# A change to a kernel

A Trainium2 kernel in Tile. Each change is traced through the code before it is run; then its result is given, and at the end why.

## The inputs

From the reference program:

~~~python
D_MODEL = 1024
BATCH = 1
SEQ = 2048
DEPTH = 1
DEC_BATCH = 8
DEC_SEQ = 4
PAST_LEN = 16384
PAGE_SIZE = 128
MIX_WIDTH = D_MODEL
SSM_WIDTH = MIX_WIDTH // 2
SSM_GROUP = 16
SSM_GROUPS = SSM_WIDTH // SSM_GROUP
SSM_STATE = 64
RET_WIDTH = MIX_WIDTH - SSM_WIDTH
RET_HEADS = 4
RET_HEAD_DIM = RET_WIDTH // RET_HEADS
RET_CHUNK = 128
ROPE_BASE = 10000.0
MEM_LEN = 256
MEM_HEADS = 4
MEM_HEAD_DIM = D_MODEL // MEM_HEADS
D_FF = 4 * D_MODEL
PROJ_WIDTH = SSM_WIDTH + 4 * RET_WIDTH
EPS = 1e-6
DT_MIN = 1e-3
DT_MAX = 1e-1
kernel_name = "hymba_s5_retnet_memxattn_step"
F32 = jnp.float32
~~~

The reference program's inputs, by name, type and shape:

~~~text
x_prompt: float32 [1, 2048, 1024]
x_sample: float32 [8, 4, 1024]
mem_prompt: float32 [1, 256, 1024]
state_s5_re: float32 [1, 8, 32, 64]
state_s5_im: float32 [1, 8, 32, 64]
state_ret: float32 [1, 8, 4, 128, 128]
cache_mem_k: float32 [1, 8, 256, 4, 256]
cache_mem_v: float32 [1, 8, 256, 4, 256]
g_mix: float32 [1, 1024]
w_in: float32 [1, 1024, 2560]
lam_re: float32 [1, 32, 64]
lam_im: float32 [1, 32, 64]
log_dt: float32 [1, 32]
b_re: float32 [1, 32, 64, 16]
b_im: float32 [1, 32, 64, 16]
c_re: float32 [1, 32, 16, 64]
c_im: float32 [1, 32, 16, 64]
d_skip: float32 [1, 512]
w_glu: float32 [1, 512, 512]
ret_gn: float32 [1, 512]
w_out: float32 [1, 1024, 1024]
g_xattn: float32 [1, 1024]
g_mem: float32 [1, 1024]
w_mq: float32 [1, 1024, 1024]
w_mk: float32 [1, 1024, 1024]
w_mv: float32 [1, 1024, 1024]
w_mo: float32 [1, 1024, 1024]
g_mlp: float32 [1, 1024]
w_up: float32 [1, 1024, 4096]
w_down: float32 [1, 4096, 1024]
g_final: float32 [1024]
~~~

## The kernel

This version passes the check below. Parts that the changes do not touch are left out, as marked.

~~~python
from collections import deque
from contextlib import ExitStack
import numpy as np
import concourse.bass as bass
import concourse.tile as tile
from concourse import mybir
from concourse._compat import with_exitstack
F32 = mybir.dt.float32
F32R = mybir.dt.float32r
I32 = mybir.dt.int32
AF = mybir.ActivationFunctionType
ALU = mybir.AluOpType
PSUM = bass.MemoryType.PSUM
DRAM = bass.MemoryType.DRAM
P = 128
# ... lines 16 to 18 left out
NB = 8
NTOK = SEQ + NS
BT = 512
NBLK = SEQ // BT
SB = 1
TM_ = BT + NS
KT = D // P
HEADS = 4
# ... lines 27 to 29 left out
NL = 8
NX = 14
NW = 3
AHEAD = 2
# ... lines 34 to 39 stand in the diff
    "e_dn": 2, "e_dn1": 1, "e_gl": 0, "e_wq": 1, "e_wq1": 1, "e_wo": 0, "e_wo1": 2, "e_mk": 1, "e_mk1": 0,
    "e_mv": 0, "e_mv1": 1, "x_s1": 1, "x_s2": 1, "x_s3": 2, "x_s4": 1, "x_s5": 0, "x_s6": 1, "x_s7": 2, "x_s8": 0,
    "x_s9": 2, "x_sa": 1, "x_g1": 2, "x_g2": 2, "x_cs": 1, "x_ro": 1, "x_zs": 2, "x_ma": 0, "x_r2": 2, "x_r3": 1,
    "x_qm": 1, "x_pm": 2, "x_qs": 2, "x_vm": 1, "x_p1": 0, "x_p2": 0, "x_t1": 2, "x_t2": 2, "x_t3": 1, "x_sq": 2,
    "x_rq": 1, "x_sr": 2, "lo": 0, "l_mk": 0, "l_mv": 0, "l_wq": 0, "l_wo": 0, "l_q": 0, "l_k": 0, "l_g": 1,
    "l_o": 0, "l_o1": 5, "l_mo": 2, "l_mo1": 1, "l_up": 5, "l_dn": 0, "l_s0": 0, "l_s1": 2, "l_s2": 0, "l_s3": 4,
    "l_gl": 0, "n_cl": 21, "n_fa": 2, "n_u": 4, "n_g": 4, "ml1": 2350, "ml2": -1050, "ld1": -1150, "sc1": -550,
    "sb1": 300, "sb2": 650, "sb3": 200, "sb4": 700, "sb5": -350, "sb7": 150, "sb8": 400, "sg1": 350, "sg2": 300,
    "sw1": 500, "re2": 300, "re3": 400, "re4": -600, "re5": 550, "rs2": 950, "rs3": 100, "rs4": -550, "rs5": 200,
# ... lines 49 to 55 stand in the diff
        self.raw = self.hl = self.lo = self.again = self.into = None
        self.tag = tag
        self.keep = False
class Side:
    def __init__(self, gen, wake):
        self.gen, self.wake, self.last, self.done = gen, wake, 0.0, False
class Model:
    RATE = {"V": (65.0, 1.042), "A": (80.0, 0.834), "G": (140.0, 2.11)}
    def __init__(self):
        self.free = dict(V=0.0, A=0.0, G=0.0, SP=0.0, DMA=0.0)
        self.bufs, self.rings, self.last, self.table = {}, {}, 0.0, None
    def name(self, tile, ring, bufs):
        self.bufs[tile.name] = dict(w={}, r={}, prev=None, ring=(self.rings.setdefault(ring, []), bufs))
        return tile
    def where(self, ap):
        dims = [tuple(d) for d in ap.ap]
        p0 = p1 = 0
        lo = ap.offset
        if ap.space != DRAM:
            row, n = dims.pop(0)
            if row:
                p0, lo = divmod(lo, row)
            p1 = p0 + n
        dims = sorted((abs(s), n) for s, n in dims if n > 1)
        w = 1 + sum((n - 1) * s for s, n in dims[:-1])
        s, n = dims[-1] if dims else (1, 1)
        return p0, p1, lo, lo + (n - 1) * s + w, s, w
    @staticmethod
    def meet(x, y):
        if x[1] and (x[1] <= y[0] or y[1] <= x[0]) or x[3] <= y[2] or y[3] <= x[2]:
            return False
        if x[4] == y[4] and x[5] <= x[4] and y[5] <= y[4]:
            d = (y[2] - x[2]) % x[4]
            return d < x[5] or x[4] - d < y[5]
        return True
    def buf(self, ap):
        d = self.bufs.setdefault(ap.name, dict(w={}, r={}, prev=None, ring=None))
        if d["ring"] is not None:
            ring, bufs = d["ring"]
            d["prev"] = ring[-bufs] if len(ring) >= bufs else None
            ring.append(ap.name)
            d["ring"] = None
        return d
    @staticmethod
    def lag(a, b):
        if a == "DMA":
            return 950.0
        if b == "DMA":
            return 1200.0
        if "PE" in (a, b):
            return 0.0 if a == b else 210.0
        return 90.0 if a == "G" else 140.0
    def after(self, eng, outs, ins, look=False):
# ... lines 109 to 135 left out
    def done(self, eng, name, outs, ins, func=None):
# ... lines 137 to 151 left out
        self.free[eng] = end
        self.last = max(self.last, end)
        self.note(eng, outs, ins, end)
class Engine:
    def __init__(self, model, eng, key):
        self.model, self.eng, self.key = model, eng, key
    def __getattr__(self, name):
        f = getattr(self.eng, name)
        def call(*args, **kw):
            outs = [x for x in ([kw["out"]] if "out" in kw else list(args[:1])) + [kw.get("accum_out")] if x is not None]
            ins = [x for x in list(args[0 if "out" in kw else 1:]) + [v for k, v in kw.items() if k not in ("out", "accum_out")]
                   if isinstance(x, bass.AP)]
            self.model.done(self.key, name, outs, ins, args[2] if name == "activation" else None)
            return f(*args, **kw)
        return call
class Either:
    def __init__(self, model, engines, key):
        self.model, self.engines, self.key = model, engines, key
    def __getattr__(self, name):
        def call(*args, **kw):
            i = SET[self.key]
            if i == 2:
                out = kw["out"] if "out" in kw else args[0]
                ins = [x for x in list(args[1:]) + [kw.get("in0"), kw.get("in1")] if isinstance(x, bass.AP)]
                n = int(np.prod(out.shape[1:]))
                when = []
                for e in self.engines:
                    c, r = Model.RATE[e.key]
                    when.append(max(self.model.free[e.key], self.model.after(e.key, [out], ins, True)) + c + r * n)
                i = int(when[1] < when[0])
            return getattr(self.engines[i], name)(*args, **kw)
        return call
class Pool:
    def __init__(self, model, pool, name):
        self.model, self.pool, self.key = model, pool, name
# ... lines 187 to 192 stand in the diff
    def spawn(self, gen, *aps):
        s = Side(gen, max(self.clock, self.model.ready(*aps)))
        self.sides.append(s)
        return s
    def resume(self, s):
        last, self.model.last = self.model.last, 0.0
        try:
            x = next(s.gen)
            s.last = self.model.last + (SET[x] if isinstance(x, str) else 200)
            if x is None or isinstance(x, str):
                s.wake = max(self.clock, s.last)
            elif isinstance(x, list):
                s.wake = max(self.clock, self.model.ready(*x))
            else:
                s.wake = max(s.wake, self.clock) + x
        except StopIteration:
            s.done = True
# ... lines 210 to 215 stand in the diff
        while True:
            due = [s for s in self.sides if s.wake <= self.clock]
            if not due:
                return
            self.resume(min(due, key=lambda s: s.wake))
    def join(self, s):
        self.until(lambda: s.done)
    def until(self, cond):
        while not cond():
            self.resume(min(self.sides, key=lambda x: x.wake))
    def finish(self, todo):
        for u in todo:
            if u.lo is not None:
# ... lines 229 to 270 left out
def tile_decoder_step(ctx: ExitStack, tc: tile.TileContext, ins: dict, outs: dict):
    nc = tc.nc
    model = Model()
    V, A, G, SY = (Engine(model, e, k) for e, k in ((nc.vector, "V"), (nc.scalar, "A"), (nc.gpsimd, "G"), (nc.sync, "SP")))
    T = nc.tensor
    def E(key):
        return Either(model, (V, G), key)
    def lasting(name, **kw):
        return Pool(model, ctx.enter_context(tc.tile_pool(name=name, bufs=1, **kw)), name)
    const, wpool, dram, com, psum = (lasting("const"), lasting("wpool"), lasting("dram", space=DRAM), lasting("com"),
# ... lines 281 to 309 left out
    V.tensor_scalar(gnh, ret_gn, 0.5, None, op0=ALU.mult)
# ... lines 311 to 313 left out
    cat_d = dram.tile([KT, P, NTOK], F32, tag="cat_d", name="cat_d")
    rs_d = dram.tile([NBLK, BT], F32, tag="rs_d", name="rs_d")
    q_d = dram.tile([4, P, 1024], F32, tag="q_d", name="q_d")
    pm_d = dram.tile([4, P, 1536], F32, tag="pm_d", name="pm_d")
# ... lines 318 to 323 stand in the diff
    def dense(name="dn"):
        return psum.tile([P, 512], F32, tag="dn", name=name, bufs=4)
    def aux(name="ax"):
        return psum.tile([P, 512], F32, tag="ra", name=name, bufs=2)
    side, held = ["sa"], {"zps": False}
    def aux2(name="ay"):
        side[0] = "sa" if held["zps"] else {"sa": "sb", "sb": "sa"}[side[0]]
        return psum.tile([P, 512], F32, tag=side[0], name=name)
    def xin():
        return com.tile([P, TM_], F32, tag="x", name="x", bufs=3)
    def act():
        return com.tile([P, 2, TM_], F32R, tag="act", name="act", bufs=NA)
    def zact():
# ... lines 337 to 342 stand in the diff
                SY.dma_start(raw[:, i * n:(i + 1) * n].rearrange("p (a b) -> p a b", a=s.shape[1]), s)
        else:
            SY.dma_start(raw, src)
        return raw
    def split_unit(raw, eng, pool=None, tag="whl", bufs=NW):
        hl = (pool or wpool).tile([P, 2, 1024], F32R, tag=tag, name=tag, bufs=bufs)
        A.activation(hl[:, 0, :], raw, AF.Copy)
        def lo():
            e = eng or min((V, G), key=lambda e: max(model.free[e.key], model.ready(hl)) + 1024 * Model.RATE[e.key][1])
# ... lines 352 to 358 stand in the diff
        m = lhsT.shape[1]
        if lhsT.dtype == F32R:
            c = max(0.4217 * n, 107.0 if m > 64 else 56.0)
# ... lines 362 to 368 stand in the diff
    def split_first(dst, src, scale=None):
        A.activation(dst[:, 0], src, AF.Copy, scale=1.0 if scale is None else scale)
    def split_rest(dst, src, scale=None):
        h = dst[:, 0].bitcast(F32)
        if scale is None:
            (V if src.space == PSUM else E("x_sr")).tensor_tensor(out=dst[:, 1], in0=src, in1=h, op=ALU.subtract)
        else:
            V.scalar_tensor_tensor(out=dst[:, 1], in0=src, scalar=scale, in1=h, op0=ALU.mult, op1=ALU.subtract)
    def split(dst, src, scale=None):
        split_first(dst, src, scale)
        split_rest(dst, src, scale)
# ... lines 380 to 383 left out
        V.tensor_tensor(out=t, in0=y, in1=y, op=ALU.mult)
        V.scalar_tensor_tensor(out=t, in0=t, scalar=-0.1875, in1=x, op0=ALU.mult, op1=ALU.mult)
        V.scalar_tensor_tensor(out=y, in0=t, scalar=0.5625, in1=y, op0=ALU.add, op1=ALU.mult)
        V.tensor_tensor(out=t, in0=y, in1=y, op=ALU.mult)
        V.scalar_tensor_tensor(out=t, in0=t, scalar=1.0 / 0.140625, in1=x, op0=ALU.mult, op1=ALU.mult)
        V.scalar_tensor_tensor(out=t, in0=t, scalar=-10.0 / 3.0, in1=t, op0=ALU.add, op1=ALU.mult)
        V.scalar_tensor_tensor(out=y, in0=t, scalar=5.0, in1=y, op0=ALU.add, op1=ALU.mult)
# ... lines 391 to 403 left out
    def stats(pool, acc, cols, eps_tag):
        n = len(cols)
        st = aux("st")
        ms = pool.tile([P, n], F32, tag=eps_tag + "ms", name="ms")
        full = [i for i, c in enumerate(cols) if c[1] == P]
        part = [i for i, c in enumerate(cols) if c[1] < P]
# ... lines 410 to 423 left out
    def spread(dst, rs, t, last=None, row=None):
        nt = min(t, BT) // P
        b = aux("sp")
        if row is not None:
            W = [8, 4, P]
# ... lines 429 to 447 left out
    def s5_setup(sp):
        cnt = [0]
        def st(shape=(P, 16), tag=None, dt=F32, bufs=1):
# ... lines 451 to 468 left out
        mul, add, sub = ALU.mult, ALU.add, ALU.subtract
# ... lines 470 to 516 left out
        bufs = []
# ... lines 518 to 594 left out
        tt(a, b_, add, out=a)
# ... lines 596 to 647 left out
        def products(out, n, x, y, tab, neg):
# ... lines 649 to 652 left out
            t1, t2, t3, t4 = (st((P, 4, 5, 16), f"cb{i}")[:, :, :n] for i in range(4))
# ... lines 654 to 697 left out
    def all_tables(jt, fhf, fl, hpi):
        W = [P, 4, 129]
        jb = jt.unsqueeze(1).to_broadcast(W)
        for b in range(4):
            by = lambda f: f[:, 4 * b:4 * b + 4].unsqueeze(2).to_broadcast(W)
# ... lines 703 to 723 left out
    def ve(key):
        return (V, G, None)[int(SET[key])]
# ... lines 726 to 733 left out
    def pt(name, shape, tag, bufs=1, dt=F32):
        return pool[name].tile(list(shape), dt, tag=tag, name=tag, bufs=bufs)
    def call(f):
        return Item(f)
# ... lines 738 to 740 left out
    def fm_item(src, view, acts, t, done, nk=KT, eng=None, order=None, tag="lo"):
        def fn(hl):
            for i, w in enumerate(view(hl)):
                out = []
                yield from fm(w, acts() if callable(acts) else acts, t, out, nk, order)
                done(i, out)
                yield
        return Item(fn, src, eng, tag=tag)
    def one(hl):
# ... lines 750 to 754 left out
    M = {}
# ... lines 756 to 789 left out
    def mem_items():
# ... lines 791 to 797 left out
        def kv(which, o):
            def done(i, out):
                ps = out[0][0]
                def ev():
                    od.join(M["ld"])
                    sg = mk((P, TM_), "wst")[:, :MEM]
                    V.tensor_tensor(out=sg, in0=ps[:, :MEM], in1=M["rb"], op=ALU.mult)
                    SY.dma_start(outs[f"m{which}T"][o], sg)
                    t = mk((P, 2, MEM), f"{which}t").bitcast(F32R)
                    split_first(t, sg)
                    split_rest(t, sg)
                    T_[which].append(t)
                M.setdefault("ev", []).append(ev)
                if which == "v" or o:
                    for e in M["ev"]:
                        e()
                    M["ev"].clear()
            return fm_item(ins[f"w_m{which}"][o], one, acts, MEM, done, eng=ve(f"e_m{which}1" if o % 2 else f"e_m{which}"), tag="l_m" + which)
        def query(h, u):
            def fn(hl):
                w = hl.rearrange("p s (d k c) -> p s d k c", d=2, k=4)
                for half in range(2):
                    ps = dense()
                    for j in range(2):
                        for d in range(2):
                            for i, (a, b) in enumerate(PASSES):
                                mm(ps[:, j * MEM:(j + 1) * MEM], w[:, a, d, 2 * half + j, :], T_["k"][2 * h + d][:, b],
                                   start=(d == 0 and i == 0), stop=(d == 1 and i == 2))
                        yield
                    sg = mk((P, TM_), "wst")[:, :512]
                    A.activation(sg, ps, AF.Copy)
                    SY.dma_start(wq_d[h, u, :, half * 512:(half + 1) * 512], sg)
            return Item(fn, ins["w_mqT"][h, u], ve("e_wq1" if u else "e_wq"), tag="l_wq")
        def output(h, u):
            def fn(hl):
                w = hl.rearrange("p s (e c) -> p s e c", e=2)
                for m in range(2):
                    ps = dense()
                    for e in range(2):
                        for i, (a, b) in enumerate(PASSES):
                            mm(ps, T_["v"][2 * h + e][:, a, m * P:(m + 1) * P], w[:, b, e, :],
                               start=(e == 0 and i == 0), stop=(e == 1 and i == 2))
                    yield
                    sg = mk((P, TM_), "wst")[:, :512]
                    A.activation(sg, ps, AF.Copy)
                    SY.dma_start(wo_d[h, u].rearrange("p (o m c) -> p m o c", o=4, m=2)[:, m],
                                 sg.rearrange("p (o c) -> p o c", o=4))
# ... lines 845 to 862 left out
        return com.tile([P, TM_], F32, tag="acc", name="acc")
    def mk(shape, tag, bufs=1, dt=F32):
# ... lines 865 to 868 left out
    def mb(shape, tag, bufs=1, dt=F32):
# ... lines 870 to 880 left out
    def mix_take(B, k, x, rest=None):
# ... lines 882 to 893 left out
        else:
            sq = mk((P, TM_), "tmp", 3)
# ... lines 896 to 912 left out
    def mix_scale(B):
        t, c0, acc = B["t"], B["c0"], B["acc"]
# ... lines 915 to 931 left out
    def first_load(B, units, side):
        B["acts"], xs, raws, hls, half = [], [], [], [], 512
        def weight(kk):
            raw = wpool.tile([P, 1024], F32, tag="raw", name="raw", bufs=3)
# ... lines 936 to 939 left out
        def part(kk, i, lo):
# ... lines 941 to 982 left out
    def tok_major(B, which, lhs, done, eng, feed):
        st = {}
        t, sample = B["t"], B["sample"]
        for kk in range(4):
            def fn(hl, kk=kk):
# ... lines 988 to 1012 left out
    def proj_v(B):
        def done(js, ps, pe):
# ... lines 1015 to 1037 left out
    def proj_u(B, nxt):
        def done(js, ps, pe):
# ... lines 1040 to 1045 left out
            for j in js:
                src = ps[j].rearrange("p (q c) -> p q c", q=16)
# ... lines 1048 to 1060 left out
    def s5_chain(B):
# ... lines 1062 to 1089 left out
        if B["sample"]:
# ... lines 1091 to 1094 left out
            W = [NS, 4, 4, 32]
# ... lines 1096 to 1099 left out
                    V.tensor_tensor(out=ue, in0=B["us"][:, 4 * be:4 * be + 4].unsqueeze(2).to_broadcast(W),
                                    in1=stm.unsqueeze(1).unsqueeze(3).to_broadcast(W), op=ALU.mult)
# ... lines 1102 to 1110 left out
        for be in range(4):
# ... lines 1112 to 1115 left out
    def s5_batch(B, be, mats, nxt):
# ... lines 1117 to 1128 left out
        V.tensor_tensor(out=A_, in0=vr, in1=co1, op=ALU.mult)
        V.tensor_tensor(out=B_, in0=vi, in1=si1, op=ALU.mult)
        E("x_s1").tensor_tensor(out=A_, in0=A_, in1=B_, op=ALU.add)
        V.tensor_tensor(out=C_, in0=vr, in1=si1, op=ALU.mult)
        yield "sb1"
        V.tensor_tensor(out=B_, in0=vi, in1=co1, op=ALU.mult)
        E("x_s2").tensor_tensor(out=B_, in0=B_, in1=C_, op=ALU.subtract)
        Y = [mb((P, 4, 129), "Yr"), mb((P, 4, 129), "Yi")]
        for i, src in ((0, A_), (1, B_)):
            E("x_s3").tensor_copy(Y[i][:, :, 0], car[i][:, 4 * be:4 * be + 4])
        yield "sb2"
        for i, src in ((0, A_), (1, B_)):
# ... lines 1141 to 1162 left out
        py = aux2("py")
# ... lines 1164 to 1173 left out
        if sample:
# ... lines 1175 to 1184 left out
            t1, t2 = tmp[:, 0], tmp[:, 1]
# ... lines 1186 to 1219 left out
        A.activation(gl, y, AF.Square, scale=4.0)
# ... lines 1221 to 1223 left out
        A.activation(gl, gl, AF.Tanh, scale=4.0 * 0.7978845608028654)
        yield "sg2"
        V.scalar_tensor_tensor(out=gl, in0=gl, scalar=1.0, in1=y, op0=ALU.add, op1=ALU.mult)
# ... lines 1227 to 1231 left out
    def head_items(B, h):
        t = B["t"]
        H = {}
        def rope(i):
            def done(_, out):
# ... lines 1237 to 1243 left out
                t2 = mk((P, TM_), "tmp", 3)
# ... lines 1245 to 1273 left out
    def retention(B, h, H, last):
        while any(not s.done for s in last):
# ... lines 1276 to 1278 left out
        hc = slice(h * P, (h + 1) * P)
# ... lines 1280 to 1288 left out
        V.tensor_tensor(out=scs, in0=psc.rearrange("p (a b) -> p a b", a=4),
                        in1=rmask[:, h, :].unsqueeze(1).to_broadcast([P, 4, P]), op=ALU.mult)
# ... lines 1291 to 1295 left out
        prev = [S[h]] + [Sv[:, c, :] for c in range(3)]
# ... lines 1297 to 1306 left out
        V.scalar_tensor_tensor(out=S[h], in0=prev[3], scalar=gc, in1=pkv[:, cs[3]], op0=ALU.mult, op1=ALU.add)
# ... lines 1308 to 1313 left out
        ve = mk((P, 4), "ve")
# ... lines 1315 to 1329 left out
        V.scalar_tensor_tensor(out=sg[:, :BT], in0=pt_, scalar=gnh[:, h:h + 1], in1=gate[:, :BT],
                               op0=ALU.mult, op1=ALU.mult)
# ... lines 1332 to 1337 left out
            G.tensor_copy(B["keep"][:, h, i], x[:, BT:B["t"]])
            if i == 2:
                B["kept"] = h + 1
    def ret_sample(B):
        vs, keep, c0 = B["vs"], B["keep"], B["c0"]
        for h in range(HEADS):
            hc = slice(h * P, (h + 1) * P)
# ... lines 1345 to 1402 left out
    def glu_items(B):
        t, c0 = B["t"], B["c0"]
        yield Item(None, side=lambda: B["s5"])
        for u in range(2):
            def done(oo, out, u=u):
                o_ = 2 * u + oo
                z = B["z"][o_]
                zs = mb((P, TM_), "gl")
                E("x_zs").tensor_tensor(out=zs[:, :t], in0=z[:, 0, :t].bitcast(F32), in1=z[:, 1, :t].bitcast(F32),
                                op=ALU.add)
                sg = mk((P, TM_), "stage", 2)
                th = mk((P, TM_), "tmp", 3)
                for ps, o, n in out:
                    A.activation(th[:, o:o + n], ps[:, :n], AF.Tanh)
                V.scalar_tensor_tensor(out=sg[:, :t].rearrange("p (c a) -> p a c", a=4),
                                       in0=th[:, :t].rearrange("p (a c) -> p a c", a=4), scalar=1.0,
                                       in1=zs[:, :t].rearrange("p (a c) -> p a c", a=4),
                                       op0=ALU.add, op1=ALU.mult)
                SY.dma_start(cat_d[o_, :, c0:c0 + t], sg[:, :t])
# ... lines 1422 to 1434 left out
        for B in blk:
# ... lines 1436 to 1458 left out
        yield Item(None, side=lambda: rets[-1])
# ... lines 1460 to 1490 left out
    def rk(shape, tag, bufs=1, dt=F32):
        return pt("rest", shape, tag, bufs, dt)
    def actl():
        return rk((P, 2, TM_), "actl", NL, F32R)
    def squares(B, o, t, lo=0):
        x, c = B["x"][o], slice(lo, t)
        if o == 0:
            if lo == 0:
                B["acc"] = shared_acc()
            A.activation(B["acc"][:, c], x[:, c], AF.Square)
        elif lo:
            if o > 1:
                V.tensor_tensor(out=B["acc"][:, c], in0=B["acc"][:, c], in1=B["sq"][:, c], op=ALU.add)
            B["sq"] = rk((P, TM_), "relu", 2)
            A.activation(B["sq"][:, c], x[:, c], AF.Square)
        else:
            sq = rk((P, TM_), "relu", 2) if "rest" in pool else xin()
            A.activation(sq[:, c], x[:, c], AF.Square)
            E("x_rq").tensor_tensor(out=B["acc"][:, c], in0=B["acc"][:, c], in1=sq[:, c], op=ALU.add)
    def rest_stats(B, tag, t):
        cols = tok_cols(B["acc"], t)
        if t > BT:
            cols.append((B["acc"][:, BT:t], NS))
        return stats(pool["rest"], B["acc"], cols, tag)
    def add_to(x, out):
        for ps, lo, n in out:
# ... lines 1517 to 1522 left out
    def normed(B, o, gain, hs, t):
        B["lo"].append(normed_split(B, o, gain, hs, t))
        squares(B, o, t)
# ... lines 1526 to 1553 left out
    def late_norm(B, n=KT):
        lo = [normed_split(B, j, g_xat, B["hs"], B["t"]) for j in B["late"][:n]]
# ... lines 1556 to 1565 left out
    def out_items(B):
# ... lines 1567 to 1569 left out
        yield Item(None, side=lambda: B["cl"])
        if B["b"] == 0:
            yield call(lambda: x_load(B, range(KT)))
        for o in range(KT):
            def done(_, out, o=o):
# ... lines 1575 to 1591 left out
    def score_items(B, h):
        keep = []
# ... lines 1594 to 1596 left out
        def both(hl):
            ws = keep + [hl.rearrange("p s (k m) -> p s k m", k=4)]
# ... lines 1599 to 1616 left out
        first.keep = h == 2 or h == (0 if B["b"] else 1)
# ... lines 1618 to 1632 left out
        V.scalar_tensor_tensor(out=nb[:, pr], in0=mx[:, pr], scalar=-1.0, in1=sc[:, pr],
                               op0=ALU.mult, op1=ALU.mult)
# ... lines 1635 to 1672 left out
    def sample_items():
# ... lines 1674 to 1677 left out
        def wide_unit(name, half, kk, lhs, after):
            def fn(hl):
                w = hl.rearrange("p s (k c) -> p s k c", k=2)
                for k2 in range(2):
                    for b in range(2):
                        mm(Z["ps"][:2 * NS], lhs(2 * kk + k2), w[:, b, k2, :],
                           start=(kk + k2 + b == 0), stop=(kk == 3 and k2 + b == 2))
                yield
                if kk == 3:
                    od.spawn(after(half, Z), Z["ps"])
            return Item(fn, ins[name][half, kk], V)
        def unit(h, part, bb):
            def fn(hl):
                if part and bb == 0 and h + 1 < HEADS:
                    od.spawn(sample_prep(h + 1, Z))
                ps = Z["ps"][:2 * NS, part * MEM:(part + 1) * MEM]
                lhs = Z["pmk" if part else "qm"]
                w = hl.rearrange("p s (b d m) -> p s b d m", b=2, d=2)
                for b2 in range(2):
                    for d in range(2):
                        for s in range(2):
                            mm(ps, flat(lhs[:, d, 2 * bb + b2]), w[:, s, b2, d, :],
                               start=(bb + b2 + d + s == 0), stop=(bb == 3 and b2 + d + s == 3))
                yield
                if bb == 3:
                    od.spawn((sample_out if part else sample_softmax)(h, Z), ps)
# ... lines 1704 to 1718 left out
        ps = Z["ps"]
        s1 = rk((NS, 512), "s1")
        A.activation(s1, ps[NS:2 * NS], AF.Copy)
        V.tensor_tensor(out=s1, in0=ps[:NS], in1=s1, op=ALU.add)
# ... lines 1723 to 1727 left out
    def sample_query(half, Z):
        pp = yield from sample_rows(Z)
        q, src = M["qs"][:, 2 * half:2 * half + 2], pp.rearrange("p (h d c) -> p h d c", h=2, d=2)
        A.activation(q[:, :, :, 0], src, AF.Copy)
        V.tensor_tensor(out=q[:, :, :, 1], in0=src, in1=q[:, :, :, 0].bitcast(F32), op=ALU.subtract)
# ... lines 1733 to 1738 left out
        V.tensor_tensor(out=x, in0=pp.rearrange("p (o c) -> p o c", o=4), in1=x, op=ALU.add)
# ... lines 1740 to 1755 left out
        V.tensor_tensor(out=s1, in0=ss[:NS], in1=s1, op=ALU.add)
        mx, sm = rk((NS, 1), "smx"), rk((NS, 1), "ssm")
        V.tensor_reduce(mx, s1, axis=mybir.AxisListType.X, op=ALU.max)
        V.tensor_scalar(mx, mx, sc, -1.0, op0=ALU.mult, op1=ALU.mult)
        A.activation(s1, s1, AF.Exp, bias=mx, scale=sc, accum_out=sm)
        V.reciprocal(sm, sm)
        V.tensor_scalar(s1, s1, sm, None, op0=ALU.mult)
# ... lines 1763 to 1776 left out
    def sample_out(h, Z):
        ps = Z["ps"][:, MEM:]
        o1 = rk((NS, 512), "s1")[:, :MEM]
        A.activation(o1, ps[NS:2 * NS], AF.Copy)
        V.tensor_tensor(out=o1, in0=ps[:NS], in1=o1, op=ALU.add)
# ... lines 1782 to 1785 left out
        o, src = M["qs"][:, h], op_[:, :2 * NS].rearrange("p (e c) -> p e c", e=2)
        A.activation(o[:, :, 0], src, AF.Copy)
        V.tensor_tensor(out=o[:, :, 1], in0=src, in1=o[:, :, 0].bitcast(F32), op=ALU.subtract)
# ... lines 1789 to 1792 left out
        return Item(None, cond=cond)
    def mo_ready(B, h):
        return until(lambda: B.get("ad", 0) > h)
    def mo_item(B, h, u):
        def done(oo, out):
            add_to(B["x"][4 * u + oo], out)
            if oo == 3:
                B["mo"] = h + u
        return fm_item(wo_d[h, u], lambda hl: several(hl, 4, 2), lambda: B["o", h], BT, done, 2, ve("e_mo1" if u else "e_mo"), tag="l_mo1" if u else "l_mo")
    def mo_last(B, u, ahead):
        keep = []
# ... lines 1804 to 1806 left out
        def both(hl):
            ws = {HEADS - 2: keep, HEADS - 1: several(hl, 4, 2)}
# ... lines 1809 to 1827 left out
    def attention_items(B):
# ... lines 1829 to 1848 left out
        last = [list(mo_last(B, u, ahead)) for u in range(2)]
        for u in range(2):
            yield from last[u]
    def mlp_items(B, nxt):
        t = B["tm"]
        a_of = {}
        pend = []
# ... lines 1856 to 1864 left out
        def up_items(g):
            a_of[g] = res = []
            for m in range(4):
                def done(_, out):
                    def ev():
                        a = actl()
                        r, r2 = rk((P, TM_), "relu", 2), rk((P, TM_), "sq")
                        for ps, lo, n in out:
                            V.scalar_tensor_tensor(out=r[:, lo:lo + n], in0=ps[:, :n], scalar=0.0,
                                                   in1=B["mrb"][:, lo:lo + n], op0=ALU.max, op1=ALU.mult)
                        A.activation(a[:, 0, :t], r[:, :t], AF.Square)
                        E("x_r2").tensor_tensor(out=r2[:, :t], in0=r[:, :t], in1=r[:, :t], op=ALU.mult)
                        E("x_r3").tensor_tensor(out=a[:, 1, :t], in0=r2[:, :t], in1=a[:, 0, :t].bitcast(F32),
                                        op=ALU.subtract)
                        res.append(a)
                    ev() if "mrb" in B else pend.append(ev)
                yield fm_item(ins["w_up"][4 * g + m], one, lambda: B["hm"], t, done, eng=ve("e_up1" if m % 2 else "e_up"), tag="l_up")
        def down_items(g):
            parts = [(0, BT // 2), (BT // 2, BT)] if g == 7 and B["last"] else [(0, t)]
            kept = {}
            for lo, hi in parts:
                for u in range(4):
                    def done(oo, out, u=u, lo=lo, hi=hi):
                        o = 2 * u + oo
                        add_to(B["x"][o], out)
                        if g == 7:
                            squares(B, o, hi, lo)
                    it = fm_item(ins["w_down"][g, u], lambda hl: several(hl, 2, 4), lambda: a_of[g],
                                 t if hi - lo == t else [(lo, hi - lo)], done, 4, ve("e_dn1" if u % 2 else "e_dn"), tag="l_dn")
                    if len(parts) > 1:
                        it.keep = u == 0
                        kept[u, lo] = it
                    if lo:
                        it.again = kept[u, 0]
                        it.src = None
                    yield it
                if g == 7:
                    def fin(lo=lo, hi=hi):
                        if lo:
# ... lines 1904 to 1932 stand in the diff
        cols = [(B["acc"][:, i:i + P], P) + ((B["sq"][:, i:i + P],) if lo else ())
                for i in range(lo, min(hi, BT), P)]
        if more:
            cols.append((B["acc"][:, BT:hi], NS))
        if not end:
            yield SET["fi0"]
        rs = stats(pool["rest"], B["acc"], cols, "nf")
        if end:
            for o in (2, 5, 7):
                A.activation(x[o][:, lo:hi], x[o][:, lo:hi], AF.Copy, scale=g_fin[:, o:o + 1])
        else:
            yield "fi1"
        rf = rk((P, TM_), "rb")
        ps = yield from spread(rf, rs, n, 4, rk((P, TM_), "sq") if n >= BT else None)
        if not end:
            yield "fi2"
        for i, o in enumerate((0, 2, 1, 3, 5, 4, 6, 7) if end else range(KT)):
# ... lines 1950 to 1956 left out
            elif o % 3 == 2 or B["last"] and o % 3 == 1:
                A.activation(xo, xo, AF.Copy, scale=g_fin[:, o:o + 1])
                G.tensor_tensor(out=xo, in0=xo, in1=rf[:, :n], op=ALU.mult)
# ... lines 1960 to 1962 left out
            (A if end and i % 2 else SY).dma_start(outs["yT"][o, :, B["b"] * BT + lo:B["b"] * BT + c.stop], x[o][:, c])
            if more:
                SY.dma_start(outs["yT"][o, :, SEQ:], x[o][:, BT:hi])
            if not end:
# ... lines 1967 to 1972 stand in the diff
            yield from attention_items(B)
            yield from mlp_items(B, nxt)
            if nxt is not None:
                yield from out_items(nxt)
    def everything():
        yield from mixer_items()
# ... lines 1979 to 1984 stand in the diff
    return np.concatenate([prompt[:n], sample, prompt[n:]], 0)
def _constants():
    f = np.float32
    out = {"ident": np.eye(P, dtype=f)}
    lg = np.log((1.0 - 2.0 ** (-5.0 - np.arange(HEADS))).astype(f)).astype(np.float64)
    i = np.arange(P, dtype=np.float64)
    m = np.zeros((P, HEADS, P))
    for h in range(HEADS):
        m[:, h, :] = np.where(i[:, None] <= i[None, :], np.exp(-(i[:, None] + 1) * lg[h]), 0.0)
# ... lines 1994 to 2025 left out
def _layout(i):
# ... lines 2027 to 2034 left out
    def tm(w):
        return c(w.reshape(4, 2, P, 512).transpose(0, 2, 1, 3)).reshape(4, P, 1024)
    w = a["w_in"][0]
    out["w_u"] = tm(w[:, :512])
    for n, nm in enumerate(("w_q", "w_k", "w_v", "w_g")):
        part = w[:, 512 * (n + 1):512 * (n + 2)]
        out[nm] = tm(part) if nm == "w_v" else fm(part)
    out["w_glu"] = c(a["w_glu"][0].reshape(4, P, 2, 2, P).transpose(2, 1, 3, 0, 4)).reshape(2, P, 1024)
    for nm in ("w_out", "w_mk", "w_mv", "w_up"):
        out[nm] = fm(a[nm][0])
    out["w_mqT"] = c(a["w_mq"][0].reshape(2, 512, 4, 2, P).transpose(2, 0, 4, 3, 1)).reshape(4, 2, P, 1024)
    out["w_moT"] = c(a["w_mo"][0].reshape(4, 2, P, 2, 512).transpose(0, 3, 2, 1, 4)).reshape(4, 2, P, 1024)
    for n in ("w_mq", "w_mo"):
# ... lines 2048 to 2053 stand in the diff
        return z.reshape(16, 2, 64).transpose(1, 2, 0).reshape(P, 16)
    ldt = np.broadcast_to(a["log_dt"][0][:, None], (32, 64))
    d4 = np.tile(a["d_skip"][0].reshape(16, 32).T, (4, 1))
    out["small"] = c(np.concatenate(
        [vec(a["g_mix"][0], 8), vec(a["g_xattn"][0], 8), vec(a["g_mem"][0], 8), vec(a["g_mlp"][0], 8),
         vec(a["g_final"], 8), vec(a["ret_gn"][0], 4), lp(a["lam_re"][0]), lp(a["lam_im"][0]), lp(ldt), d4], 1))
    bc = [a[nm][0].reshape(16, 2, 64, 16).transpose(1, 2, 0, 3).reshape(P, 4, 4, 16) for nm in ("b_re", "b_im")]
    bc += [a[nm][0].reshape(16, 2, 16, 64).transpose(1, 3, 0, 2).reshape(P, 4, 4, 16) for nm in ("c_re", "c_im")]
    out["bc"] = c(np.stack(bc, 0).transpose(2, 1, 0, 3, 4))
    st = [a[nm][0].reshape(NB, 16, 2, 64).transpose(2, 3, 1, 0).reshape(P, 16, NB)
          for nm in ("state_s5_re", "state_s5_im")]
    out["s5h0"] = c(np.stack(st, 1))
    out["sret"] = c(a["state_ret"][0].transpose(1, 2, 0, 3))
    ck = a["cache_mem_k"][0].reshape(4, 2, MEM, HEADS, 2, P)
    out["cK"] = c(ck.transpose(3, 0, 5, 1, 4, 2)).reshape(HEADS, 4, P, 1024)
    cv = a["cache_mem_v"][0].reshape(4, 2, 2, P, HEADS, MEM)
    out["cV"] = c(cv.transpose(4, 0, 3, 1, 2, 5)).reshape(HEADS, 4, P, 1024)
    return out
_OUTS = {"yT": (KT, P, NTOK), "mkT": (KT, P, MEM), "mvT": (KT, P, MEM), "s5p": (2, P, 16), "s5s": (P, 2, 16, NB),
         "retP": (HEADS, P, P), "retS": (HEADS, P, NB, P)}
def kernel(**inputs):
# ... lines 2075 to 2081 stand in the diff
    with tile.TileContext(nc) as tc:
        tile_decoder_step(tc, ins, outs)
    r = _run(nc, [{"in_" + k: v for k, v in arrays.items()}], core_ids=[0])
    g = {k: r.results[0]["out_" + k] for k in _OUTS}
    y = g["yT"].reshape(D, NTOK).T
    mk = g["mkT"].reshape(D, MEM).T.reshape(1, 1, MEM, HEADS, MEM)
    mv = g["mvT"].reshape(D, MEM).T.reshape(1, 1, MEM, HEADS, MEM)
    sp = g["s5p"].reshape(2, 2, 64, 16).transpose(0, 3, 1, 2).reshape(2, 1, 1, 32, 64)
    ss = g["s5s"].reshape(2, 64, 2, 16, NB).transpose(2, 4, 3, 0, 1).reshape(2, 1, NB, 32, 64)
    rp = g["retP"].reshape(1, 1, HEADS, P, P)
    rsm = g["retS"].transpose(2, 0, 1, 3).reshape(1, NB, HEADS, P, P)
    c = np.ascontiguousarray
    return (c(y[:SEQ]).reshape(1, SEQ, D), c(y[SEQ:]).reshape(NB, 4, D), c(sp[0]), c(sp[1]), c(rp), c(mk), c(mv),
            c(ss[0]), c(ss[1]), c(rsm))
~~~

## The check

Each version is built for the chip and then run in the instruction-level simulator with its race detector on. The run must end, and the outputs must be finite and agree with the reference within bounds. A version can fail by a data race, a semaphore race, a deadlock, NaN or inf, wrong values, a read of memory that it has not written, or a refusal by the build. The simulator fills memory that was never written with NaN and refuses most reads of bytes that still belong to an earlier tile. Tile gives a tile its slot at its first write; tiles of one tag take their slots in the order in which the code first writes them, while other ready work may be reordered; a deadlock over slots is found when the kernel is built. The race detector takes semaphore waits and drains, with what follows from them, as order. Queue order serves between TensorE's matmuls and transposes, except in the row-tile case below; on another engine it does not order a compute instruction's write after an earlier compute instruction's read, whatever the distance. It also counts as data races, when nothing orders them, two engines on one PSUM bank and 32-partition quadrant, reads included; two matmuls from different row tiles of one tiling mode into one bank and quadrant; and two Pool instructions in which different Q7 cores both read or both write the same 16 partitions, the cores being counted from each operand's start partition. A wait on an engine's compute instruction covers its earlier compute instructions. Most reads of SBUF or PSUM bytes last written under another tensor's name are refused, padding included.

## Change 1, to the kernel above

~~~diff
--- before.py
+++ after.py
@@ -34,6 +34,8 @@
 MAGIC = 12582912.0
 EPS = 1e-6
 PASSES = ((0, 0), (0, 1), (1, 0))
+HQ = TM_ // 2
+JOBS = ("A11", "A12", "S2", "S1", "S3", "S4", "A22")
 GAMMA = [1.0 - 2.0 ** (-5.0 - h) for h in range(HEADS)]
 SET = {"e_v": 0, "e_v1": 2, "e_u": 1, "e_u1": 1, "e_q": 2, "e_q0": 1, "e_k": 1, "e_k0": 0, "e_g": 2, "e_g0": 1,
     "e_o": 0, "e_o1": 1, "e_mq": 1, "e_mq1": 1, "e_mo": 0, "e_mo1": 2, "e_ma": 2, "e_mb": 0, "e_up": 1, "e_up1": 2,
@@ -49,7 +51,8 @@
     "lc1": 3100, "kv1": 7400, "at0": -1000, "at1": 0, "at2": 1200, "at3": -1500, "at5": 2050, "sk1": 1700,
     "sr1": -200, "sp1": 1350, "sx1": 2400, "sx2": 50, "so1": 450, "ms0": 700, "ms1": -1200, "fi0": 700, "fi1": 2750,
     "fi2": 3600, "q1": 200, "sa1": -550, "sa2": 400, "st1": 100, "st2": 700, "st3": -350, "st4": 350, "st5": 150,
-    "st6": 1000, "st7": -1500, "tb1": -450, "tb2": 450, "tb3": 1450, "tb4": 150}
+    "st6": 1000, "st7": -1500, "tb1": -450, "tb2": 450, "tb3": 1450, "tb4": 150,
+    "l_ds": 4, "x_hs": 2, "x_hq": 2, "x_hl": 2, "q_h": 250, "ws": 700, "ws1": 1500, "ws2": 5000}
 class Item:
     def __init__(self, fn, src=None, eng=None, side=None, cond=None, tight=False, tag="lo"):
         self.fn, self.src, self.eng, self.side, self.cond, self.tight = fn, src, eng, side, cond, tight
@@ -187,6 +190,7 @@
     def tile(self, shape, dt, tag, name, bufs=1):
         return self.model.name(self.pool.tile(shape, dt, tag=tag, name=name, bufs=bufs), (self.key, tag), bufs)
 class Order:
+    log=[]
     def __init__(self, model, load, split):
         self.clock, self.sides, self.model, self.load, self.split = 0.0, [], model, load, split
         self.far = 2
@@ -210,6 +214,27 @@
             self.sides.remove(s)
         self.model.last = max(last, self.model.last)
     def work(self, out, ins, cost):
+        t=self.model.after('PE',[out],ins,True)
+        idle=max(0,t-self.clock)
+        import re,collections
+        sh=lambda a: re.sub(r"_?\d+$","",a.name)
+        if idle>0:
+            who=[]
+            for ap in ins:
+                x=self.model.where(ap)
+                for y,(u,e) in self.model.buf(ap)["w"].items():
+                    if self.model.meet(x,y): who.append((u+self.model.lag(e,"PE"),"w",sh(ap),e))
+            x,d=self.model.where(out),self.model.buf(out)
+            for k in "wr":
+                for y,(u,e) in d[k].items():
+                    if e!="PE" and self.model.meet(x,y): who.append((u+self.model.lag(e,"PE"),k,sh(out),e))
+            p=self.model.bufs.get(d["prev"])
+            if p is not None:
+                for k in "wr":
+                    for u,e in p[k].values():
+                        if e!="PE": who.append((u+self.model.lag(e,"PE"),"prev"+k,d["prev"],e))
+            w=max(who,default=(0,"?","?","?"))
+            Order.log.append((self.clock/1000,idle/1000,sh(out))+w[1:])
         self.clock = max(self.clock, self.model.after("PE", [out], ins)) + cost
         self.model.note("PE", [out], ins, self.clock)
     def poll(self):
@@ -318,6 +343,7 @@
     tab_d = dram.tile([4, P, 1032], F32, tag="tab_d", name="tab_d")
     wq_d = dram.tile([HEADS, 2, P, 1024], F32, tag="wq_d", name="wq_d")
     wo_d = dram.tile([HEADS, 2, P, 1024], F32, tag="wo_d", name="wo_d")
+    s_d = dram.tile([16, P, 4, 512], F32, tag="s_d", name="s_d")
     def consts():
         for t, name in late:
             SY.dma_start(t, ins[name])
@@ -337,6 +363,7 @@
         return com.tile([P, 2, TM_], F32R, tag="z", name="z", bufs=4)
     def load_unit(src, into=None):
         raw = into() if into else wpool.tile([P, 1024], F32, tag="raw", name="raw", bufs=3)
+        src = src() if callable(src) else src
         if isinstance(src, (list, tuple)):
             n = 1024 // len(src)
             for i, s in enumerate(src):
@@ -352,7 +379,7 @@
             e.tensor_tensor(out=hl[:, 1, :], in0=raw, in1=hl[:, 0, :].bitcast(F32), op=ALU.subtract)
         return hl, lo
     od = Order(model, load_unit, split_unit)
-    def mm(out, lhsT, rhs, start, stop):
+    def mm(out, lhsT, rhs, start, stop, **kw):
         n = 1
         for d in rhs.shape[1:]:
             n *= d
@@ -362,7 +389,7 @@
         else:
             c = max(1.69 * n, 214.0)
         od.work(out, [lhsT, rhs], c)
-        T.matmul(out, lhsT, rhs, start=start, stop=stop)
+        T.matmul(out, lhsT, rhs, start=start, stop=stop, **kw)
     def tr(out, in_, idn):
         od.work(out, [in_, idn], 109.0)
         T.transpose(out, in_, idn)
@@ -1904,29 +1931,150 @@
                             od.join(B["fin"])
                         B["fin"] = od.spawn(final(B, lo, hi), B["acc"])
                     yield call(fin)
-        def mixed(items):
-            for i in items:
+        def hidden(g, c):
+            h, ops = t // 2, a_of[g]
+            b11, b12, b21, b22 = (c[:, :, i, :h] for i in range(4))
+            def sub(out, a, b):
+                E("x_hs").tensor_tensor(out=out, in0=a, in1=b, op=ALU.subtract)
+            def keep(name, src):
+                before = divmod(7 * g + JOBS.index(name) - NL, 7)
+                while g and B["prog"] < 14 * before[0] + 8 + before[1]:
+                    yield 300
+                yield [src]
+                a = actl().rearrange("p a (s c) -> p a s c", s=2)
+                A.activation(a[:, :, 0, :h], src, AF.Copy)
+                yield [a]
+                E("x_hl").tensor_tensor(out=a[:, :, 1, :h], in0=src, in1=a[:, :, 0, :h].bitcast(F32), op=ALU.subtract)
+                ops[name] = a
+                yield SET["q_h"]
+            yield [c]
+            t2 = rk((P, 2, HQ), "t2")[:, :, :h]
+            yield from keep("A11", b11)
+            sub(b11, b12, b11)
+            sub(t2, b22, b11)
+            yield from keep("A12", b21)
+            sub(b21, b21, t2)
+            yield from keep("S2", t2)
+            sub(b12, b22, b12)
+            yield from keep("S1", b11)
+            yield from keep("S3", b12)
+            yield from keep("S4", b22)
+            yield from keep("A22", b21)
+        def up_seven(g):
+            a_of[g] = {}
+            c_of = {}
+            for m in range(4):
+                def done(_, out, m=m):
+                    def ev():
+                        if m == 0:
+                            c_of[0] = rk((P, 2, 4, HQ), "hc")
+                        c = c_of[0]
+                        r = rk((P, TM_), "relu", 2)
+                        for ps, lo, n in out:
+                            V.scalar_tensor_tensor(out=r[:, lo:lo + n], in0=ps[:, :n], scalar=0.0,
+                                                   in1=B["mrb"][:, lo:lo + n], op0=ALU.max, op1=ALU.mult)
+                        v = r[:, :t].rearrange("p (a b) -> p a b", a=2)
+                        E("x_hq").tensor_tensor(out=c[:, m // 2, 2 * (m % 2):2 * (m % 2) + 2, :t // 2], in0=v, in1=v, op=ALU.mult)
+                        if m == 3:
+                            hid[g] = od.spawn(hidden(g, c))
+                    if m == 0 and g:
+                        while not hid[g - 1].done:
+                            od.resume(hid[g - 1])
+                    ev() if "mrb" in B else pend.append(ev)
+                yield fm_item(ins["w_up"][4 * g + m], one, lambda: B["hm"], t, done, eng=ve("e_up1" if m % 2 else "e_up"), tag="l_up")
+        def seven(g, u, name, st):
+            h = t // 2
+            def job(w):
+                v = w.rearrange("p s (k m c) -> p s k m c", k=2, m=2)
+                while name not in a_of[g]:
+                    od.resume(hid[g])
+                for m in range(2):
+                    if name in ("A11", "S1"):
+                        st[name, m] = (aux2 if name == "S1" and not held["zps"] else dense)("m7")
+                    ps = st["S1" if name in ("S1", "S4") else "A11", m] if name != "A12" else aux("m7")
+                    for k in range(2):
+                        for i, (a, b) in enumerate(PASSES):
+                            mm(ps[:, :h], v[:, a, k, m, :], a_of[g][name][:, k, b, :h],
+                               start=(name in ("A11", "A12", "S1") and k + i == 0), stop=(k == 1 and i == 2), skip_group_check=True)
+                        yield
+                    o = 4 * u + m + (2 if name in ("A22", "S1", "S3") else 0)
+                    lo = h if name in ("S2", "S4", "S1", "S3") else 0
+                    V.tensor_tensor(out=B["x"][o][:, lo:lo + h], in0=ps[:, :h], in1=B["x"][o][:, lo:lo + h], op=ALU.add)
+                    if name == "A22" and g == 7:
+                        squares(B, o - 2, t)
+                        squares(B, o, t)
+                B["prog"] = 14 * g + 7 * u + JOBS.index(name) + 1
+            return job
+        def down_seven(g):
+            jobs = []
+            for u in range(2):
+                st = {}
+                for name in JOBS:
+                    src = {"A11": ("w", 0), "A22": ("w", 1), "A12": ("w", 3), "S2": ("s", 0), "S1": ("s", 1),
+                           "S3": ("s", 2), "S4": ("s", 3)}[name]
+                    jobs.append((seven(g, u, name, st), src + (2 * g + u,)))
+            for a, b in zip(jobs[0::2], jobs[1::2]):
+                def fn(hl, a=a, b=b):
+                    for i, j in enumerate((a, b)):
+                        yield from j[0](hl[:, :, 512 * i:512 * i + 512])
+                yield Item(fn, seven_src(a[1], b[1]), tag="l_ds")
+            if g == 7:
+                yield call(lambda: B.__setitem__("fin", od.spawn(final(B, 0, t), B["acc"])))
+        def mixed(items, part=1.0):
+            for n, i in enumerate(items):
                 yield i
+                if i.src is not None and int((n + 1) * part) == int(n * part):
+                    continue
                 if B["sample"]:
                     for _ in range(WHEN.count(count[0])):
                         yield from next(smp)
                 count[0] += 1
         count, smp = [0], sample_items()
         yield call(lambda: B.__setitem__("ms", od.spawn(mlp_scale(), B["acc"])))
-        yield from up_items(0)
+        hid = {}
+        B["prog"] = 0
+        use = [B["b"] > 0 and not (B["last"] and g == 7) for g in range(8)]
+        yield from (up_seven if use[0] else up_items)(0)
         yield Item(None, side=lambda: B["ms"])
         for g in range(8):
             if g < 7:
-                yield from mixed(up_items(g + 1))
+                yield from mixed((up_seven if use[g + 1] else up_items)(g + 1))
             if g == 6 and nxt is not None:
                 def pre():
                     nxt["cl"] = od.spawn(cat_load(nxt))
                     x_load(nxt, range(NX - KT))
                 yield call(pre)
-            yield from mixed(down_items(g))
+            yield from mixed(down_seven(g), 4.0 / 7.0 + 1e-6) if use[g] else mixed(down_items(g))
         if B["sample"]:
             for x in smp:
                 yield from x
+    summed = set()
+    def sums():
+        for n in range(16):
+            for h in (slice(0, 256), slice(256, 512)):
+                q = rk((P, 4, 256), "wsum")
+                SY.dma_start(q, ins["w_s"][n][:, :, h])
+                yield [q]
+                yield SET["ws1"]
+                for out, a, b, op in ((1, 1, 2, ALU.add), (2, 0, 2, ALU.subtract), (0, 1, 0, ALU.subtract),
+                                      (3, 3, 0, ALU.subtract)):
+                    G.tensor_tensor(out=q[:, out], in0=q[:, a], in1=q[:, b], op=op)
+                    yield SET["ws"]
+                yield [q]
+                yield SET["ws1"]
+                SY.dma_start(s_d[n][:, :, h], q)
+                yield SET["ws2"]
+            summed.add(n)
+    def seven_src(a, b):
+        def src(x):
+            while x[0] == "s" and x[2] not in summed:
+                od.resume(M["sums"])
+            return (ins["w_s"] if x[0] == "w" else s_d)[x[2]]
+        def get():
+            if a[0] == b[0] and a[2] == b[2]:
+                return [src(a)[:, a[1]:b[1] + 1:b[1] - a[1]]]
+            return [src(x)[:, x[1]].rearrange("p (a b) -> p a b", a=1) for x in (a, b)]
+        return get
     def final(B, lo, hi):
         n, c, more, x = hi - lo, slice(lo, min(hi, BT)), hi > BT, B["x"]
         end = B["last"] and hi == BT
@@ -1967,6 +2115,7 @@
                 yield 900 if B["last"] else 700
     def rest_items():
         yield opener("rest")
+        yield call(lambda: M.__setitem__("sums", od.spawn(sums())))
         yield call(lambda: setattr(od, "keep", lambda raw, eng: split_unit(raw, eng, pool["rest"], "kv", 1)))
         for B in blk:
             nxt = blk[B["b"] + 1] if B["b"] + 1 < NBLK else None
@@ -1979,6 +2128,18 @@
         yield from rest_items()
     with tc.manual_schedule():
         od.run(everything())
+        import collections,re
+        print('clock',od.clock,'idle',sum(x[1] for x in Order.log),{k:round(v) for k,v in model.free.items()})
+        c=collections.Counter()
+        for x in Order.log:
+            c[(int(x[0]//100)*100,)]+=x[1]
+        print('by 100us',{k[0]:round(v,1) for k,v in c.items()})
+        c=collections.Counter()
+        for x in Order.log:
+            if 1.0<=x[0]<3000.0: c[(x[2],x[3],re.sub(r"_?\d+$","",x[4]),x[5])]+=x[1]
+        for k,v in c.most_common(25): print(k,round(v,1))
+        for x in Order.log:
+            if 1.0<=x[0]<3000.0 and x[1]>2.0 and 1.0>0: print(round(x[0],1),round(x[1],2),*x[2:])
         pool.pop("rest_cm").__exit__(None, None, None)
 def _columns(prompt, sample):
     n = (SB + 1) * BT
@@ -2048,6 +2209,8 @@
         w = a[n][0]
         out[n + "s"] = np.stack([tm(w[:, :512]), tm(w[:, 512:])], 0)
     out["w_down"] = c(a["w_down"][0].reshape(8, 4, P, 4, 2, P).transpose(0, 3, 2, 4, 1, 5)).reshape(8, 4, P, 1024)
+    dn = a["w_down"][0].reshape(8, 2, 2, P, 2, 2, 2, P).transpose(0, 4, 5, 2, 3, 1, 6, 7).reshape(16, 2, 2, P, 512)
+    out["w_s"] = c(np.stack([dn[:, 0, 0], dn[:, 1, 1], dn[:, 1, 0], dn[:, 0, 1]], 2))
     def vec(g, n):
         return g.reshape(n, P).T
     def lp(z):
@@ -2075,7 +2238,7 @@
     import concourse.bacc as _bacc
     from concourse.bass_utils import run_bass_kernel_spmd as _run
     arrays = {**_layout(inputs), **_constants()}
-    nc = _bacc.Bacc("TRN2", target_bir_lowering=False, num_devices=1)
+    nc = _bacc.Bacc("TRN2", target_bir_lowering=False, num_devices=1, dynamic_dma_scratch_size=1024)
     ins = {k: nc.dram_tensor("in_" + k, v.shape, mybir.dt.from_np(v.dtype), kind="ExternalInput").ap()
            for k, v in arrays.items()}
     outs = {k: nc.dram_tensor("out_" + k, s, F32, kind="ExternalOutput").ap() for k, s in _OUTS.items()}
~~~

### Trace

1. The diff, in order.
 - Constants `HQ = TM_ // 2`, the `JOBS` order, new `SET` keys.
 - `Order.log` and model-only bookkeeping in `work`.
 - DRAM tile `s_d` [16, P, 4, 512]; `load_unit` accepts a callable source; `mm` forwards `skip_group_check`.
 - `hidden`, `up_seven`, `seven`, `down_seven`: seven products in place of eight. They use tags `actl` (NL slots), `t2`, `hc`, `relu`, and PSUM `dn`, `ra`, `sa`/`sb`.
 - `mixed` gains `part`; `use` picks the scheme per block and g.
 - `sums`: tag `wsum`, GpSimd adds, stores to `s_d`; `seven_src` chooses `w_s` or `s_d`.
 - `rest_items` spawns `sums`; prints after `od.run`.
 - Host array `w_s`; `dynamic_dma_scratch_size=1024`.

2. Layout of `w_s`. Rows of w_down split as g, axis1 (2), axis2 (2), P; columns as u, M-half, m, P. The transpose `(0, 4, 5, 2, 3, 1, 6, 7)` makes axis2 the K block and puts axis1, m, c in the 512 columns. In `up_seven`, m = 2·axis1 + axis2 goes to `c[:, m // 2, 2 * (m % 2):...]`, so axis1 is the k index and axis2 the block. `seven` views `(k m c)`. They agree. The stack order is A11, A22, A21, A12.

3. Do the sums match? `(1, 1, 2, add)` gives A22+A21 = S1 in slot 1; `(2, 0, 2, subtract)` gives A11−A21 = S3; `(0, 1, 0, subtract)` gives S1−A11 = S2; `(3, 3, 0, subtract)` gives A12−S2 = S4. `down_seven` reads S2, S1, S3, S4 at 0, 1, 2, 3. Match.

4. Right-hand operands: b11 becomes T1 = B12−B11, t2 = B22−T1, b21 becomes B21−T2 = −T4, b12 becomes B22−B12 = T3. Each is taken by `keep` before it is overwritten, where it must be. The accumulator begun by A11 goes M1, M1+M6, +M7, −M4, and S1's goes M5, M5+M3. The adds into x land at C11 = M1+M2, C12 = M1+M6+M5+M3, C22 = M5+M1+M6+M7, C21 = M1+M6+M7−M4. The algebra is right.

5. PSUM. Continuing with start False in the same tile adds where the bit is set, as the Trainium skill's PSUM page states; only A11, A12 and S1 start, each in its own bank. A read between accumulations is a synchronised read, which that page allows. Whether a sample's held bank meets S1's `sa`/`sb` rests on left-out lines.

6. SBUF space. TM_ is 544 if NS is 32 (4 tokens × NB 8). `hc` is 2·4·272·4 = 8704 bytes, `t2` is 2·272·4 = 2176, `wsum` is 4·256·4 = 4096: 14976 added. The Trainium skill's SBUF page gives the descriptor scratch as 16 KiB; reduced to 1024 bytes it frees 15360. 384 bytes are left over from the growth, so the change does not enlarge the total.

7. `s_d` before read: `src` runs `od.resume(M["sums"])` until n is in `summed`, which is added after both halves' stores are issued. The store precedes the load in the code and Tile tracks the dependency. `wsum` reuse also waits on the store by Tile's tracking. Closed.

8. `actl` ring in steady state. `NL = 8`, and the diff leaves it at 8. `hidden(g)` takes 7 tiles. All of a g's tiles are read by u = 0 and again by u = 1, so A11's tile is freed only by job 8 of `down_seven(g)`. For g = 1, A12 (index 1): 7+1−8 = 0, `before` = (0, 0), wait until prog ≥ 8, which is A11 with u = 1 of g = 0. A11 (index 0) gives −1, `before` = (−1, 6), threshold 0: the eighth slot, free at once. For g = 6, A22 (index 6): 40, so (5, 5), threshold 83, reached by S4 with u = 1 of g = 5. The guard is exact for seven tiles per g.

9. Does the guard also hold where the schemes meet? `use = [B["b"] > 0 and not (B["last"] and g == 7) for g in range(8)]`. In block 0 all are False: 4 + 4 tiles, 8 slots. Block 1 starts after block 0's down jobs have been written. In the last block `use[6]` is True and `use[7]` False. At g = 6 the loop runs `mixed((up_seven if use[g + 1] else up_items)(g + 1))`, thus `up_items(7)`, and only afterwards `down_seven(6)`.

10. `up_items(7)` has no prog guard. Its `done` runs `ev()` at once, since `"mrb" in B` holds after the `B["ms"]` join, and `ev` does `a = actl()` with `A.activation(a[:, 0, :t], r[:, :t], AF.Square)`. Four tiles m = 0..3 are first written here. Their matmul readers are in `down_items(7)`, after all of `down_seven(6)`.

11. Count the live tiles. By `hidden(6)` seven belong to g = 6: some or all are written before `up_items(7)`, the rest when `seven` does `while name not in a_of[g]: od.resume(hid[g])`. None is freed before job 8 of `down_seven(6)`. Job 7 (A22, u = 0) needs the seventh. The four of g = 7 precede these jobs in the code. At job 7, 7 + 4 = 11 tiles must be live in 8 slots, whichever of the two groups is written first.

12. Could engines run past it? Suppose hidden(6) is complete. Tiles n..n+6 are g = 6, n+7 takes the free slot, and n+8 (m = 1) needs slot n, freed by A11, u = 1. The Square waits on ACT, whose instructions `tc.manual_schedule()` keeps in the order in which the code writes them. Job 8 is in the fourth item of `down_seven(6)`; its weights need `A.activation(hl[:, 0, :], raw, AF.Copy)`, and with `NW = 3` buffers of `whl` and items m = 2, m = 3 before it, that copy comes after the blocked Square. PE waits for the copy, ACT for PE. If hidden(6) is only partly written, its last tile, that of A22, is among the ones left without a slot before job 7. Either way a cycle closes.

13. Weighing: algebra, layout, space growth and `s_d` ordering close on printed lines. The slot cycle in the last block at g = 6 is certain on every schedule and is found while the kernel is built, so it would be met before any value is computed. The forecast is a deadlock over `actl` slots.

Verdict before the run: it deadlocks (chance of passing: 6 in 100).

### Result

The version deadlocked.

~~~text
DeadlockException: Deadlock detected!
Tile raw_27643 (needed by I-27644, InstDMACopy from kernel.py::168) is waiting for a slot of tag 'raw' (without tag= or offset=, a tile's tag is its name) of pool 'wpool' (bufs=3); all of that tag's slots are held by raw_27532, raw_27569, raw_27606.
Tile actl_27560 (needed by I-27564, InstActivation from kernel.py::168) is waiting for a slot of tag 'actl' (without tag= or offset=, a tile's tag is its name) of pool 'rest' (bufs=8); all of that tag's slots are held by actl_27251, actl_27378, actl_27405, actl_27447, actl_27458, actl_27479, actl_27489, actl_27523.
If the tiles on a line above must be live at the same time, raise bufs= for their tag or give some of them another tag.
  line 2245, in kernel: with tile.TileContext(nc) as tc:
~~~

## Trying a fix

Steps 9 to 12 found this fault. The eight holders, actl_27251 to actl_27523, fit seven tiles of g = 6 plus the first of `up_items(7)`; actl_27560 is its second, and raw_27643 waits behind it. `up_items(7)` must follow `down_seven(6)`.

~~~diff
--- before.py
+++ after.py
@@ -2038,5 +2038,6 @@
         yield Item(None, side=lambda: B["ms"])
         for g in range(8):
-            if g < 7:
+            late_up = g < 7 and use[g] and not use[g + 1]
+            if g < 7 and not late_up:
                 yield from mixed((up_seven if use[g + 1] else up_items)(g + 1))
             if g == 6 and nxt is not None:
@@ -2046,4 +2047,6 @@
                 yield call(pre)
             yield from mixed(down_seven(g), 4.0 / 7.0 + 1e-6) if use[g] else mixed(down_items(g))
+            if late_up:
+                yield from mixed(up_items(g + 1))
         if B["sample"]:
             for x in smp:
~~~

All seven tiles of g = 6 have had their last reads written before the four of g = 7 are first written, so at most eight `actl` slots are needed and no reader stands behind its writer. No tile or byte is added. The order changes only in the last block. What remains is a race or a wrong value that the deadlock hid, and left-out item handling. A pass is likelier than not. Chance of passing: 75 in 100.

The patched version passed the check.

The run confirms that writing `up_items(7)` after `down_seven(6)` removes the slot deadlock; the patched version was not run on a chip. The patch cures the fault and keeps all seven products, but gives up the overlap of the two groups. "`up_items(7)` must follow `down_seven(6)`" is too strong: m = 0 had a slot, and m = 1 needs only the one that A11 with u = 1 frees. "No reader stands behind its writer" holds only in this sense: no read that must free a slot stands behind the write that waits for that slot. No other printed handover needs mending.

## Why change 1 failed

The rule that decides the case comes from the message and the check: a tile takes its slot at its first write, in the order in which the code writes the tiles of a tag, and keeps it until its last reader has run. Under `tc.manual_schedule()`, a first write without a free slot also holds back what the code has written behind it on its engine. Before the change every g used four tiles, so two neighbouring groups just filled `NL = 8`.

On a chip. The build stops while the instructions are being ordered, so no program exists and nothing reaches a chip.

The trace in hindsight. The forecast was right, by the right cause. Steps 9, 10 and 12 decided it. Step 11's "must be live" is too strong: with all seven tiles of g = 6 written, job 7 needs those seven, and m = 1 to 3 of g = 7 are not read by a matmul before `down_items(7)`. Their first writes could wait for the slots that u = 1 frees, if nothing the jobs need were queued behind them; step 12 supplies that missing part. The message bears out the full `actl` tag and the blocked activation, and its `raw` line fits the ACT wait. The guard arithmetic recounts to 0, 8 and 83, the space growth to 14976 bytes. Step 6's NS of 32 follows from `c(y[SEQ:]).reshape(NB, 4, D)` with `NB = 8`. Step 5's doubt about a held bank and step 10's `"mrb" in B` rest on left-out lines. The pass of the patched version bears out the algebra, the space and the `s_d` order for the simulator.

To carry over. When a change adds a scheme that holds more tiles of a shared tag and guards its own allocations, count the live tiles where it hands over to the old scheme, whose allocations have no guard. Take the order in which the code writes the two groups, and find which queued instruction a missing slot holds back.
